# A change to a kernel

A Trainium2 kernel in Tile. Each change is traced through the code before it is run; then its result is given, and at the end why.

## The inputs

From the reference program:

~~~python
D_MODEL = 1024
BATCH = 1
SEQ = 256
DEPTH = 1
CHUNK = 64
Q_BLOCK = 128
EPS = 1e-6
FOX_HEADS = 4
FOX_DIM = 128
GDN_HEADS = 4
GDN_DK = 128
GDN_DV = 128
GDN_CONV = 4
SB_HEADS = 4
SB_DIM = 128
MEM_TOKENS = 256
MEM_HEADS = 4
MEM_DIM = 128
D_FF = 2816
FFN_CONV = 3
N_BRANCH = 3
FOX_W = FOX_HEADS * FOX_DIM
GDN_KW = GDN_HEADS * GDN_DK
GDN_VW = GDN_HEADS * GDN_DV
SB_W = SB_HEADS * SB_DIM
MEM_W = MEM_HEADS * MEM_DIM
IN_SPLITS = (
    FOX_W, FOX_W, FOX_W, FOX_HEADS,
    GDN_KW, GDN_KW, GDN_VW, GDN_HEADS, GDN_HEADS, GDN_VW,
    SB_W, SB_W, SB_W,
    N_BRANCH * D_MODEL,
)
N_IN = sum(IN_SPLITS)
D_MIX = D_MODEL
N_ATTN_HEADS = 8
ATTN_HEAD_DIM = 64
D_ATTN = N_ATTN_HEADS * ATTN_HEAD_DIM
D_POOL = D_MIX - D_ATTN
POOL_WINDOWS = (2, 4, 8, 16)
N_POOL_GROUPS = len(POOL_WINDOWS)
POOL_GROUP_DIM = D_POOL // N_POOL_GROUPS
D_IN = 3 * D_ATTN + D_POOL
MOBA_BLOCK = 256
MOBA_TOPK = 3
Q_CHUNK = 32
N_MEM = 256
XA_HEADS = 4
XA_HEAD_DIM = D_MODEL // XA_HEADS
def setup_inputs(seed=0):
    out = dict(first_inputs(seed))
    for name, value in second_inputs(seed + 1).items():
        if name != "x":
            out[name + "_2"] = value
    return out
def setup_inputs(seed=0):
    import zlib
    import numpy as np
    out = dict(_drawn_inputs(seed))
    spreads = {}
    factors = {'norm_mix': 3.277,
     'fox_qnorm': 8.0,
     'fox_knorm': 8.0,
     'gdn_onorm': 6.936,
     'gate_bias': 8.0,
     'norm_xq': 8.0,
     'norm_mem': 8.0,
     'mq_norm': 8.0,
     'mk_norm': 8.0,
     'norm_ffn': 12.602,
     'ffn_conv_b': 24.774,
     'ffn1_pre_g_2': 64.0,
     'ffn1_post_g_2': 64.0,
     'mix_pre_g_2': 48.081,
     'pool_scale_2': 56.432,
     'mix_post_g_2': 54.945,
     'xa_pre_g_2': 8.0,
     'mem_g_2': 6.633,
     'xa_post_g_2': 63.22,
     'ffn2_pre_g_2': 64.0,
     'ffn2_post_g_2': 64.0}
    for name, (base, spread) in spreads.items():
        noise = np.random.default_rng([zlib.crc32(name.encode()), seed]).standard_normal(out[name].shape)
        drawn = base * np.exp(spread * noise) if base else spread * noise
        out[name] = __import__('jax').numpy.asarray(drawn.astype(out[name].dtype))
    for name, factor in factors.items():
        out[name] = (out[name] * factor).astype(out[name].dtype)
    return out
~~~

## The kernel

This version passes the check below. Parts that the changes do not touch are left out, as marked.

~~~python
import numpy as np
import concourse.bass as bass
import concourse.tile as tile
from concourse import mybir
F32 = mybir.dt.float32
F32R = mybir.dt.float32r
AF = mybir.ActivationFunctionType
ALU = mybir.AluOpType
AX = mybir.AxisListType
PSUM = bass.MemoryType.PSUM
P = 128
T = 256
D = 1024
DFF = 2816
NFF = DFF // P
# ... lines 16 to 18 left out
LN_EXP = "natural_log_exp_and_others"
# ... lines 20 to 25 left out
VEC, NVEC = columns((
    ("eps1", 1), ("eps128", 1), ("eps4", 1), ("sgn", 1), ("rowbias", 1), ("alog", 1), ("norm_mix", 8),
    ("ones", P),
    ("norm_xq", 8), ("norm_mem", 8), ("norm_ffn", 8),
    ("ffn1_pre_g_2", 8), ("ffn1_post_g_2", 8), ("mix_pre_g_2", 8), ("mix_post_g_2", 8),
    ("xa_pre_g_2", 8), ("mem_g_2", 8), ("xa_post_g_2", 8), ("ffn2_pre_g_2", 8),
    ("ffn2_post_g_2", 8),
    ("gate_bias", 24), ("ffn_conv", 3 * 2 * NFF), ("ffn_conv_b", 2 * NFF), ("gdn_conv", 48),
# ... lines 34 to 43 left out
def const_tables():
# ... lines 45 to 66 left out
    inc = np.where(q <= r, 0.0, NEG)
    put("foxm", np.concatenate([inc, np.zeros((P, P)), inc], 1))
    rel0 = np.where(q <= r, q - r, NEG)
    put("alibi", np.concatenate([rel0, (q - r) - P, rel0], 1))
    t = np.arange(16)
    put("cnt", np.broadcast_to(np.stack([1.0 / np.minimum(t + 1, w) for w in (2, 4, 8, 16)])
# ... lines 73 to 85 stand in the diff
        self.pieces = []
        kper = 1024 // ncols
        k0 = 0
        for name, c, nk in loads:
            for ka in range(0, nk, kper):
                kb = min(nk, ka + kper)
                self.pieces.append({"src": (name, c, ka * ncols, kb * ncols), "k": (k0 + ka, k0 + kb)})
            k0 += nk
class Stream:
    def __init__(self, K):
        self.K = K
        self.threads = []
        self.pending = []
        self.ld = self.sp = 0
        self.pcs = []
    def spawn(self, gen):
        self.threads.append(gen)
        self.advance(gen)
# ... lines 104 to 113 left out
    def flush(self):
        while self.pending and (self.pending[0].ready is None or self.pending[0].ready()):
            j = self.pending.pop(0)
            j.done(j.ps)
    def set_jobs(self, jobs):
        self.pcs = [(j, p) for j in jobs for p in j.pieces]
    def split_to(self, n):
        while self.sp < min(n, len(self.pcs)):
            self.load_to(self.sp + 1)
            self.K.split_weight(self.pcs[self.sp][1])
            self.sp += 1
    def load_to(self, n):
        while self.ld < min(n, len(self.pcs)):
            self.K.load_weight(self.pcs[self.ld][1])
            self.ld += 1
    def run(self):
# ... lines 130 to 137 stand in the diff
            if pc is job.pieces[-1]:
                self.pending.append(job)
            self.flush()
            self.step()
        while self.threads or self.pending:
            self.step()
class Kern:
    def __init__(self, tc, pools, aps):
        self.tc = tc
        self.nc = tc.nc
        self.p = pools
        self.w = aps
        self.n = 0
    def nm(self, s):
        self.n += 1
        return f"{s}_{self.n}"
    def V(self, name, j=0):
        o, _ = VEC[name]
        return self.vec[:, o + j:o + j + 1]
# ... lines 157 to 162 left out
    def a4(self, dt=F32, tag="a4"):
        bufs = {"a4": 12, "g": 12, "sg": 2}[tag]
        return self.p["a"].tile([P, 4, T], dt, tag=tag, bufs=bufs, name=self.nm(tag))
    def g4(self):
        return self.a4(F32, "g")
    def s2(self):
        return self.p["s2"].tile([P, 2, T], F32, tag="s2", name=self.nm("s2"))
    def s1(self, tag="s1"):
        w = 16 + T if tag == "row" else T
        return self.p["s1"].tile([P, w], F32, tag=tag, name=self.nm(tag))
    def tiny(self, w):
        return self.p["tiny"].tile([P, w], F32, tag=f"tiny{w}", name=self.nm("tiny"))
# ... lines 175 to 180 left out
    def tt(self, out, a, b, op, eng=None):
        (eng or self.nc.vector).tensor_tensor(out, a, b, op=op)
    def table(self, name):
        self.nc.scalar.preload_act_table_set(name)
    def load_weight(self, pc):
        name, c, a, b = pc["src"]
        raw = self.p["raw"].tile([P, 1024], F32, tag="raw", name=self.nm("raw"))
        pc["raw"] = raw[:, :b - a]
        self.nc.sync.dma_start(pc["raw"], self.w[name][c][:, a:b])
    def split_weight(self, pc):
        _, _, a, b = pc["src"]
        m = b - a
        hi = self.p["wh"].tile([P, 1024], F32R, tag="wh", name=self.nm("wh"))[:, :m]
        lo = self.p["wl"].tile([P, 1024], F32R, tag="wl", name=self.nm("wl"))[:, :m]
        self.nc.scalar.activation(hi, pc["raw"], AF.Copy)
        self.nc.vector.tensor_tensor(lo, pc["raw"], hi.bitcast(F32), op=ALU.subtract)
        pc["hl"] = hi, lo
    def products(self, job, pc):
        nt = job.ncols // P if job.kind == "a" else 2
        if job.ps is None:
            job.ps = [self.pmm() for _ in range((nt + 1) // 2)]
        act = job.act()
        hi, lo = pc["hl"]
        ka, kb = pc["k"]
        for n in range(nt):
            out = job.ps[n // 2][:, n % 2, :]
            for k in range(ka, kb):
                xh, xl = act(k)
                if job.kind == "a":
                    s = (k - ka) * job.ncols + n * P
                    terms = ((hi[:, s:s + P], xh), (lo[:, s:s + P], xh), (hi[:, s:s + P], xl))
                else:
                    ts = slice(n * P, n * P + P)
                    s = slice((k - ka) * 256, (k - ka) * 256 + 256)
                    terms = ((xh[:, ts], hi[:, s]), (xh[:, ts], lo[:, s]), (xl[:, ts], hi[:, s]))
                for i, (a, b) in enumerate(terms):
                    self.mm(out, a, b, k == 0 and i == 0 and n % 2 == 0, k == job.nk - 1 and i == 2)
    def new_act(self, nk, tag="a4"):
        n4 = (nk + 3) // 4
        his = [self.a4(F32R, tag) for _ in range(n4)]
        los = [self.a4(F32R, tag) for _ in range(n4)]
# ... lines 222 to 236 stand in the diff
        nc = self.nc
        if st["last"] is not None:
            if st["acc"] is None:
                st["acc"] = st["last"]
            else:
                nc.gpsimd.tensor_tensor(st["acc"], st["acc"], st["last"], op=ALU.add)
        q = self.p["sq"].tile([P, 2, T], F32, tag="sq", name=self.nm("sq"))
        nc.scalar.activation(q, src, AF.Square)
        st["last"] = q
    def sq_rows(self, st, eps="eps1", scale=1.0 / D, urgent=False, col=False):
        nc = self.nc
        ps = self.pat()
        parts = []
        if urgent:
            for tl in (st["acc"], st["last"]):
                parts += [tl[:, 0, :], tl[:, 1, :]]
        else:
            nc.gpsimd.tensor_tensor(st["acc"], st["acc"], st["last"], op=ALU.add)
            one = self.s1()
            nc.gpsimd.tensor_tensor(one, st["acc"][:, 0, :], st["acc"][:, 1, :], op=ALU.add)
# ... lines 257 to 260 left out
        if col:
# ... lines 262 to 266 left out
        rb = self.p["rb"].tile([P, T + 2], F32, tag="rb", name=self.nm("rb"))
        nc.scalar.activation(rb[:, :w], ps[:, :w], AF.Ln, scale=scale, bias=self.V(eps))
        nc.scalar.activation(rb[:, :w], rb[:, :w], AF.Exp, scale=-0.5)
        return rb
    def headnorm(self, src, dst, g, scale, eps):
        nc = self.nc
        js = [slice(0, 2), slice(2, 4)]
        sqs = [self.s2() for _ in js]
        for j, q in zip(js, sqs):
            nc.scalar.activation(q, src[:, j, :], AF.Square)
        yield
        for j, q in zip(js, sqs):
# ... lines 279 to 281 left out
            nc.scalar.activation(r, ps.rearrange("p (a t) -> p a t", a=2), AF.Ln, scale=scale, bias=self.V(eps))
            nc.scalar.activation(r, r, AF.Exp, scale=-0.5)
            if g is None:
                nc.vector.tensor_tensor(dst[:, j, :], src[:, j, :], r, op=ALU.mult)
# ... lines 286 to 288 left out
    def rb2(self, rb, n=2):
        return rb[:, None, 0:T].to_broadcast([P, n, T])
    def softmax_pv(self, src, causal, scale, vs, outs):
# ... lines 292 to 303 left out
        for qb, o, w in segs:
            nc.scalar.activation(pr[:, o:o + w], src[:, o:o + w], AF.Exp, bias=mx[:, qb:qb + 1],
                                 scale=scale, accum_out=sm[:, qb:qb + 1])
# ... lines 307 to 344 left out
    ps = K.pat()
# ... lines 346 to 360 left out
    ps = K.pat()
# ... lines 362 to 366 left out
    nc.scalar.activation(e, e, AF.Exp, scale=-1.0)
# ... lines 368 to 383 left out
    ps = K.pat()
# ... lines 385 to 392 left out
def moba_pair(K, hp, q, k, v, y):
    nc = K.nc
    po = []
    def head(e):
        hh = 2 * hp + e
        hs = slice(64 * e, 64 * e + 64)
        ps = K.pat()
# ... lines 400 to 412 left out
    ps = K.pat()
# ... lines 414 to 424 left out
class Gdn:
    def __init__(self, K):
        self.K = K
        self.gated = False
    def rows(self, ps, rb):
        K, nc = self.K, self.K.nc
        R = slice(0, 68)
        v, e, c = K.s1("row")[:, :T], K.s1("row")[:, :T], K.s1("row")[:, :T]
        nc.vector.tensor_tensor(v[R], ps[R, 0, :], rb[R, :T], op=ALU.mult)
        b, m = K.tiny(1), K.tiny(1)
        nc.vector.tensor_tensor(b[R], K.V("rowbias")[R], K.V("sgn")[R], op=ALU.mult)
        nc.vector.tensor_scalar(v[R], v[R], K.V("sgn")[R], b[R], op0=ALU.mult, op1=ALU.add)
        nc.scalar.activation(m[R], K.V("alog")[R], AF.Exp)
        nc.vector.tensor_scalar(m[R], m[R], -1.0, None, op0=ALU.mult)
        nc.scalar.activation(e[R], v[R], AF.Abs)
        nc.scalar.activation(e[R], e[R], AF.Exp, scale=-1.0)
        nc.scalar.activation(e[R], e[R], AF.Ln, bias=1.0)
        nc.vector.scalar_tensor_tensor(v[R], v[R], 0.0, e[R], op0=ALU.max, op1=ALU.add)
        nc.vector.tensor_scalar(v[R], v[R], m[R], None, op0=ALU.mult)
        nc.vector.tensor_tensor_scan(c[R], K.C("rst")[R], v[R], 0.0, ALU.mult, ALU.add)
        self.cf = K.p["c"].tile([4, T], F32, name="cf")
        nc.vector.tensor_scalar(self.cf, c[0:4], -float(P) ** 0.5, None, op0=ALU.mult)
        tl = K.s1("row")[:, :T]
        G = slice(64, 68)
        c4 = c[G].rearrange("p (n c) -> p n c", n=4)
        nc.vector.tensor_tensor(tl[G].rearrange("p (n c) -> p n c", n=4),
                                c4[:, :, 63:64].to_broadcast([4, 4, 64]), c4, op=ALU.subtract)
        self.c, self.tl = c, tl
# ... lines 453 to 455 left out
    def gates(self):
        K, nc = self.K, self.K.nc
        c, tl, v8 = self.c, self.tl, self.v8
        ident = K.C("ident")
        pc = K.pat()
        for t in range(2):
            nc.tensor.transpose(pc[:, t * 128:t * 128 + 68], c[0:68, t * P:t * P + P], ident[0:68, 0:68])
            nc.tensor.transpose(pc[:, 256 + t * 128:256 + t * 128 + 4], tl[64:68, t * P:t * P + P],
                                ident[64:68, 64:68])
        cols = K.p["tiny"].tile([P, 4, 4, 2], F32, tag="cols", bufs=1, name=K.nm("cols"))
        pcv = pc.rearrange("p (a t m) -> p a m t", a=2, t=2)
        lb, gc, be, tail = (cols[:, i] for i in range(4))
# ... lines 468 to 470 left out
        nc.vector.tensor_tensor(be, lb, gc, op=ALU.add)
        ecol = K.p["tiny"].tile([P, 4, 4, 2], F32, tag="ecol", bufs=1, name=K.nm("ecol"))
# ... lines 473 to 480 left out
        self.egl = K.p["tiny"].tile([P, 4, 4], F32, tag="egl", bufs=1, name=K.nm("egl"))
        nc.scalar.activation(self.egl, pg[:, :16].rearrange("p (h n) -> p h n", h=4), AF.Exp)
        E, self.egB, Eb = K.g4(), K.g4(), K.g4()
        for j in range(2):
            hs = slice(2 * j, 2 * j + 2)
# ... lines 486 to 488 left out
            gcb = gc[:, hs, :].rearrange("p h t -> p (h t)")[:, :, None].to_broadcast([P, 4, P])
            nc.vector.tensor_tensor(v8(E[:, hs, :]), pg.rearrange("p (a m) -> p a m", a=4), gcb, op=ALU.subtract)
            nc.scalar.activation(self.egB[:, hs, :], pg.rearrange("p (a m) -> p a m", a=2), AF.Exp)
            nc.scalar.activation(E[:, hs, :], E[:, hs, :], AF.Abs)
            nc.scalar.activation(E[:, hs, :], E[:, hs, :], AF.Exp, scale=-1.0)
# ... lines 494 to 497 left out
            nc.scalar.activation(Eb[:, hs, :], pb.rearrange("p (a m) -> p a m", a=2), AF.Exp)
            nc.gpsimd.tensor_tensor(Eb[:, hs, :], Eb[:, hs, :], E[:, hs, :], op=ALU.mult)
# ... lines 500 to 502 left out
        Em, Eu = K.g4(), K.g4()
        nc.gpsimd.tensor_tensor(v8(Em), v8(E), cm("m1l"), op=ALU.mult)
        nc.gpsimd.tensor_tensor(v8(Em), v8(Em), ebb, op=ALU.mult)
        nc.gpsimd.tensor_tensor(v8(Eu), v8(Eb), cm("u1"), op=ALU.mult)
        nc.gpsimd.tensor_tensor(v8(E), v8(E), cm("uinc"), op=ALU.mult)
        self.Ec, self.Eb, self.Em, self.Eu = E, Eb, Em, Eu
# ... lines 509 to 521 stand in the diff
        ident = K.C("ident")
        while not self.gated:
            yield
        f2 = lambda a, j: a[:, 2 * j:2 * j + 2, :].rearrange("p a b -> p (a b)")
        kbe, ktail, vb = K.g4(), K.g4(), K.g4()
        kbe4, ktail4, vb4 = (a.rearrange("p h (t m) -> p h t m", t=2) for a in (kbe, ktail, vb))
        def tokens(src, t):
            pt = K.pat()
            for h in range(4):
                nc.tensor.transpose(pt[:, h * P:h * P + P], src[:, h, t * P:t * P + P], ident)
            p4 = pt.rearrange("p (h m) -> p h m", h=4)
            cb = lambda col: col[:, :, t:t + 1].to_broadcast([P, 4, P])
            if src is k:
                nc.vector.tensor_tensor(kbe4[:, :, t, :], p4, cb(self.ebe), op=ALU.mult)
                nc.vector.tensor_tensor(ktail4[:, :, t, :], p4, cb(self.etail), op=ALU.mult)
            else:
                nc.vector.tensor_tensor(vb4[:, :, t, :], p4, cb(self.eb), op=ALU.mult)
# ... lines 539 to 552 left out
        for j in range(2):
            pk, pq = K.pat(), K.pat()
            for i in range(4):
                h, t = 2 * j + i // 2, i % 2
                ts = slice(t * P, t * P + P)
# ... lines 558 to 564 left out
        nc.vector.tensor_tensor(v8(M), idb, v8(M), op=ALU.subtract)
        nc.vector.tensor_tensor(v8(MT), idb, v8(MT), op=ALU.subtract)
# ... lines 567 to 571 left out
        for s in (2, 4, 8, 16, 32):
# ... lines 573 to 593 left out
            me, mo = flat(halves(m8)[:, :, :, 0, :]), flat(halves(mt8)[:, :, :, 1, :])
# ... lines 595 to 651 left out
class Box:
    def __init__(self):
        self.v = None
    def ready(self):
        return self.v is not None
def model(K, aps):
    nc = K.nc
    p = K.p
    st = Stream(K)
    jobs = []
    x = p["x"].tile([P, 8, T], F32, tag="x", name="x")
    done = set()
    has = lambda *names: (lambda: all(n in done for n in names))
    def job(loads, ncols, act, cb, **kw):
        jobs.append(Job(loads, ncols, act, cb, **kw))
    def group(name, n, cb):
        left = [n]
        def f(ps, *a):
            cb(ps, *a)
            left[0] -= 1
            if left[0] == 0:
                done.add(name)
        return f
    def mark(gen, name, then=None):
        yield from gen
        done.add(name)
        if then:
            then()
    def fm(w, c0, n, act, rb, dst, name, k=8, **kw):
        g = group(name, n, lambda ps, j: K.tt(dst(2 * j), ps[0], K.rb2(rb.v), ALU.mult))
        for j in range(n):
            job([(w, c0 + j, k)], 256, lambda: act.v, lambda ps, j=j: g(ps, j), ready=rb.ready, **kw)
    def tm(w, c0, n, act, rb, dst, name, **kw):
        def put(ps, j):
            for t in range(2):
                nc.scalar.activation(dst(j)[:, t, :], ps[0][:, t, :], AF.Copy, scale=rb.v[:, T + t:T + t + 1])
        g = group(name, n, put)
        for j in range(n):
            job([(w, c0 + j, 8)], 256, lambda: act.v, lambda ps, j=j: g(ps, j), kind="b", ready=rb.ready, **kw)
    class Lazy:
        def __init__(self, make):
            self.make, self.t = make, None
        def __call__(self):
            if self.t is None:
                self.t = self.make()
            return self.t
    def pair_of(*lz):
        return lambda n: lz[n // 4]()[:, n % 4:n % 4 + 2, :]
    def tm_of(lz):
        return lambda j: lz().rearrange("p (t a) b -> p t (a b)", t=2)[:, :, 256 * j:256 * j + 256]
    def rows(sq, rb, wait=1, **kw):
# ... lines 703 to 714 stand in the diff
                xs = x[:, m:m + 2, :]
                K.tt(xs, xs, q, ALU.add)
                for e in range(2):
                    K.split(box["a"], m + e, x[:, m + e, :], K.V(gain, m + e))
                K.sq_add(sq, xs)
            left[0] -= 1
            if left[0] == 0:
                nact.v = box["a"]
# ... lines 723 to 756 stand in the diff
                nc.scalar.activation(f[m // 4]()[:, m % 4, :], ps[0][:, i, :], AF.Copy, scale=K.V(post_g, m))
            left[0] -= 1
# ... lines 759 to 765 stand in the diff
    xact, xrb, xsq = Box(), Box(), K.sq_begin()
    nc.sync.dma_start(K.vec[:, 0:NVEC0], aps["vec"][:, 0:NVEC0])
    K.table(LN_EXP)
    for j in range(2):
        nc.sync.dma_start(x[:, 2 * j:2 * j + 2, :], aps["xT"][:, 2 * j:2 * j + 2, :])
    xa = K.new_act(8)
    xact.v = xa
    def start_part(js):
        for j in js:
            for i in range(2):
# ... lines 776 to 789 stand in the diff
            yield
            yield from G.gates()
        st.spawn(th())
    job([("w_small", 0, 8)], 128, lambda: xact.v, small_in, ready=xrb.ready)
    for i in range(3):
        for j in range(2):
            job([("w_in", 2 * i + j, 8)], 256, lambda: xact.v, lambda ps, i=i, j=j: gdn_in(ps, i, j), ready=xrb.ready)
    sq_, sk_, sv_ = (Lazy(K.a4) for _ in range(3))
    yc, ya, yb = Box(), Box(), Box()
    def heads(fn, q, k, v, y, name, gap, tag="a4", pre=()):
        def th():
            for g in pre:
                yield from g()
            y.v = K.new_act(4, tag)
            vt = v().rearrange("p (t a) b -> p t (a b)", t=2)
            yield from stagger([fn(K, h, q(), k(), vt, y.v) for h in range(4)], gap)
        return mark(th(), name)
    def then(name, k, f):
        def th():
            while name not in done:
                yield
            f()
        return th()
    fm("w_in", 8, 2, xact, xrb, pair_of(sq_), "sq")
    fm("w_in", 10, 2, xact, xrb, pair_of(sk_), "sk")
    tm("w_in", 12, 2, xact, xrb, tm_of(sv_), "sv")
    def go_stick():
        nc.vector.tensor_scalar(sq_(), sq_(), P ** -0.5, None, op0=ALU.mult)
        st.spawn(heads(stick_head, sq_, sk_, sv_, yc, "stick", 2))
    sgb = {}
    def gates(b):
        sg = [Lazy(lambda: K.a4(tag="sg")) for _ in range(2)]
        sgb[b] = sg
        left = [4]
        dst = pair_of(*sg)
        def cb(ps, j):
            K.tt(dst(2 * j), ps[0], K.rb2(xrb.v), ALU.mult)
            left[0] -= 1
            if left[0] == 0:
                K.table("sigmoid_and_others")
# ... lines 830 to 836 stand in the diff
                K.table(LN_EXP)
                done.add(f"gate{b}")
        for j in range(4):
            job([("w_in", 20 + 4 * b + j, 8)], 256, lambda: xact.v, lambda ps, j=j: cb(ps, j))
    mixed = [Lazy(K.a4) for _ in range(2)]
    mact = Box()
    def mix(w, y, b, name, first, last):
        dm = pair_of(*mixed)
        left = [2]
        def cb(pss, c):
            if last and mact.v is None:
                mact.v = K.new_act(8)
            dg = pair_of(*sgb[b])
            for i in range(2):
                n = 4 * c + 2 * i
                if first:
                    K.tt(dm(n), pss[i], dg(n), ALU.mult)
                else:
                    t = K.s2()
                    K.tt(t, pss[i], dg(n), ALU.mult)
                    K.tt(dm(n), dm(n), t, ALU.add, None if last else nc.gpsimd)
                if last:
                    for e in range(2):
                        K.split(mact.v, n + e, dm(n)[:, e, :])
            left[0] -= 1
            if left[0] == 0:
                done.add("mixed" if last else "mix" + name)
        for c in range(2):
            job([(w, c, 4)], 512, lambda: y.v, lambda ps, c=c: cb(ps, c), need=has(name))
    gates(2)
    mix("w_oc", yc, 2, "stick", True, False)
    fq, fk, fv = (Lazy(K.a4) for _ in range(3))
    gz = Lazy(K.g4)
    fm("w_in", 14, 2, xact, xrb, pair_of(fq), "fq")
    fm("w_in", 16, 2, xact, xrb, pair_of(fk), "fk")
    tm("w_in", 18, 2, xact, xrb, tm_of(fv), "fv")
    class CF:
        pass
    def go_fox():
# ... lines 876 to 888 stand in the diff
            K.tt(O, O, gz(), ALU.mult)
            for h in range(4):
# ... lines 891 to 897 stand in the diff
            a = K.new_act(8, tag)
            s = K.sq_begin()
            for j in range(4):
                src = K.s2()
                nc.sync.dma_start(src, aps[name][:, 2 * j:2 * j + 2, :])
                for i in range(2):
                    K.split(a, 2 * j + i, src[:, i, :], K.V(gain, 2 * j + i))
                K.sq_add(s, src)
                yield
            act.v = a
            yield
            rb.v = K.sq_rows(s, col=True)
        return act, rb, th
    m1act, m1rb, m1load = load_mem("memT", "norm_mem", "g")
    m2act, m2rb, m2load = load_mem("memT_2", "mem_g_2", "a4")
    mk, mq, mv = Lazy(K.g4), Lazy(K.a4), Lazy(K.a4)
# ... lines 914 to 922 stand in the diff
    ym = Box()
    def go_mem():
        def th():
            yield from K.headnorm(mq(), mq(), K.V("mq_norm"), 1.0 / P, "eps1")
            while not ("mkn" in done and "mv" in done):
                yield
            ym.v = K.new_act(4)
            vt = mv().rearrange("p (t a) b -> p t (a b)", t=2)
# ... lines 931 to 949 stand in the diff
        def cb(ps, j):
# ... lines 951 to 988 stand in the diff
    q2, k2, v2 = (Lazy(K.g4) for _ in range(3))
    yact = Box()
    fm("w_in_2", 0, 2, act, rb, pair_of(q2), "q2", need=act.ready)
    fm("w_in_2", 2, 2, act, rb, pair_of(k2), "k2")
    tm("w_in_2", 4, 2, act, rb, tm_of(v2), "v2")
    pool_left = [2]
    def go_moba():
        nc.vector.tensor_scalar(q2(), q2(), 0.125, None, op0=ALU.mult)
        vt = v2().rearrange("p (t a) b -> p t (a b)", t=2)
        st.spawn(mark(stagger([moba_pair(K, hp, q2(), k2(), vt, yact.v) for hp in range(4)], 2), "moba"))
    def pool_unit(ps, j, r):
        tiles = []
        for i in range(2):
            g = 2 * j + i
            w = 2 << g
            cur = K.s1("row")
            nc.gpsimd.memset(cur[:, 0:16], 0.0)
            K.tt(cur[:, 16:], ps[0][:, i, :], r[:, 0:T], ALU.mult)
            pin = K.s1()
            nc.vector.tensor_copy(pin, cur[:, 16:])
            d = 1
            while d < w:
                nxt = K.s1("row")
                nc.gpsimd.memset(nxt[:, 0:16], 0.0)
                nc.gpsimd.tensor_tensor(nxt[:, 16:], cur[:, 16:], cur[:, 16 - d:16 + T - d], op=ALU.add)
# ... lines 1014 to 1016 left out
            dd = K.s1("row")
            nc.vector.tensor_tensor(dd[:, 0:16], cur[:, 16:32], cnt, op=ALU.mult)
            nc.vector.tensor_scalar(dd[:, 16:T], cur[:, 32:], 1.0 / w, None, op0=ALU.mult)
            nc.gpsimd.tensor_tensor(pin, dd[:, 0:T], pin, op=ALU.subtract)
# ... lines 1021 to 1023 left out
        for g, dd in tiles:
            pp = K.pat()
            K.mm(pp[:, :T], K.poolw[:, g, :], dd, True, True)
            y = K.s1("row")[:, :T]
            nc.scalar.activation(y, pp[:, :T], AF.Copy, scale=K.V("pool_scale_2", g))
            K.split(yact.v, 4 + g, y)
            yield
        pool_left[0] -= 1
        if pool_left[0] == 0:
            done.add("pool")
    def pool_cb(ps, j):
        st.spawn(pool_unit(ps, j, rb2.v))
    rb2 = rb
# ... lines 1037 to 1043 stand in the diff
    def go_xa():
        yx.v = K.new_act(8, "g")
        tq = lambda m: xq[m // 4]()[:, m % 4, :]
        tk = lambda m: xk[m // 4]()[:, m % 4, :]
# ... lines 1048 to 1056 stand in the diff
                yield
            f()
        st.threads.append(th())
# ... lines 1060 to 1070 stand in the diff
    watch(["v2"], go_moba)
    watch(["xq"], go_xa)
    st.set_jobs(jobs)
    st.load_to(1)
    start_part((0,))
    st.split_to(1)
    start_part((1,))
    for j in range(2, 4):
        nc.sync.dma_start(x[:, 2 * j:2 * j + 2, :], aps["xT"][:, 2 * j:2 * j + 2, :])
    st.load_to(2)
    nc.sync.dma_start(K.vec[:, NVEC0:], aps["vec"][:, NVEC0:])
    start_part((2, 3))
    st.split_to(2)
    for j in range(4):
        K.sq_add(xsq, x[:, 2 * j:2 * j + 2, :])
# ... lines 1086 to 1092 stand in the diff
    nc = tc.nc
    with ExitStack() as es:
        pool = lambda name, bufs, **kw: es.enter_context(tc.tile_pool(name=name, bufs=bufs, **kw))
        pools = {
            "x": pool("x", 1), "c": pool("c", 1), "a": pool("a", 12), "s2": pool("s2", 6), "s1": pool("s1", 3),
            "tiny": pool("tiny", 4), "sq": pool("sq", 2), "rb": pool("rb", 2),
            "wh": pool("wh", 4), "wl": pool("wl", 4), "raw": pool("raw", 4),
            "pmm": pool("pmm", 3, space=PSUM), "pat": pool("pat", 5, space=PSUM),
        }
        c = pools["c"]
        K = Kern(tc, pools, aps)
        K.vec = c.tile([P, NVEC], F32, name="vec")
        K.con = c.tile([P, NCON], F32, name="con")
        K.poolw = c.tile([P, 4, P], F32, name="poolw")
        K.ypad = c.tile([P, 4, 260], F32, name="ypad")
        with tc.manual_schedule():
            nc.gpsimd.memset(K.ypad[:, :, 0:4], 0.0)
            model(K, aps)
def pack(w, tiles, ncols, ksplit=None):
    kt = w.shape[0] // P
    w4 = w.reshape(kt, P, w.shape[1] // P, P)[:, :, tiles]
    npc = ncols // P
    nch = len(tiles) // npc
    w5 = w4.reshape(kt, P, nch, npc, P)
    out = np.ascontiguousarray(w5.transpose(2, 1, 0, 3, 4)).reshape(nch, P, kt * ncols)
    if ksplit is None:
        return out
    res = np.zeros((nch * len(ksplit), P, 2048), np.float32)
    for c in range(nch):
        k = 0
        for i, n in enumerate(ksplit):
            res[c * len(ksplit) + i, :, :n * ncols] = out[c, :, k * ncols:(k + n) * ncols]
            k += n
    return res
def layout(inp):
    a = {k: np.asarray(v) for k, v in inp.items()}
    out = {}
    def fm(v):
        return np.ascontiguousarray(v[0].T.reshape(8, P, T).transpose(1, 0, 2))
    out["xT"], out["memT"], out["memT_2"] = fm(a["x"]), fm(a["mem"]), fm(a["mem_2"])
# ... lines 1133 to 1148 left out
    for name in ("norm_mix", "norm_xq", "norm_mem", "norm_ffn", "ffn1_pre_g_2", "ffn1_post_g_2",
                 "mix_pre_g_2", "mix_post_g_2", "xa_pre_g_2", "mem_g_2", "xa_post_g_2", "ffn2_pre_g_2",
                 "ffn2_post_g_2", "gate_bias", "ffn_conv_b", "pool_scale_2", "fox_qnorm", "fox_knorm",
# ... lines 1152 to 1177 left out
def kernel(**inputs):
# ... lines 1179 to 1182 left out
    aps = {}
    for name, a in arrays.items():
        aps[name] = nc.dram_tensor(name, a.shape, mybir.dt.from_np(a.dtype), kind="ExternalInput").ap()
    aps["out"] = nc.dram_tensor("out_0_dram", (P, 8, T), F32, kind="ExternalOutput").ap()
# ... lines 1187 to 1191 left out
~~~

## The check

Each version is built for the chip and then run in the instruction-level simulator with its race detector on. The run must end, and the outputs must be finite and agree with the reference within bounds. A version can fail by a data race, a semaphore race, a deadlock, NaN or inf, wrong values, a read of memory that it has not written, or a refusal by the build. The simulator fills memory that was never written with NaN and refuses most reads of bytes that still belong to an earlier tile. Tile gives a tile its slot at its first write; tiles of one tag take their slots in the order in which the code first writes them, while other ready work may be reordered; a deadlock over slots is found when the kernel is built.

## Change 1, to the kernel above

~~~diff
--- before.py
+++ after.py
@@ -73,13 +73,14 @@
                                .astype(np.float32)[None], (P, 4, 16)))
     return c
 class Job:
-    def __init__(self, loads, ncols, act, done, kind="a", need=None, ready=None):
+    def __init__(self, loads, ncols, act, done, kind="a", need=None, full=None, ready=None):
         self.loads = loads
         self.ncols = ncols
         self.act = act
         self.done = done
         self.kind = kind
         self.need = need
+        self.full = full
         self.ready = ready
         self.ps = None
         self.nk = sum(n for _, _, n in loads)
@@ -130,8 +131,8 @@
         for i, (job, pc) in enumerate(self.pcs):
             self.split_to(i + SPLIT_AHEAD)
             self.load_to(i + LOAD_AHEAD)
-            if job.need is not None and pc is job.pieces[0]:
-                while not job.need():
+            for cond, at in ((job.need, job.pieces[0]), (job.full, job.pieces[-1])):
+                while cond is not None and pc is at and not cond():
                     assert self.threads, job.loads
                     self.step()
             self.K.products(job, pc)
@@ -222,15 +223,20 @@
         def act(k):
             return his[k // 4][:, k % 4, :], los[k // 4][:, k % 4, :]
         return act
-    def split(self, act, k, src, g=None, lo_eng=None):
-        nc = self.nc
+    def split_hi(self, act, k, src, g=None):
+        if g is None:
+            self.nc.scalar.activation(act(k)[0], src, AF.Copy)
+        else:
+            self.nc.scalar.activation(act(k)[0], src, AF.Copy, scale=g)
+    def split_lo(self, act, k, src, g=None, eng=None):
         hi, lo = act(k)
         if g is None:
-            nc.scalar.activation(hi, src, AF.Copy)
-            self.tt(lo, src, hi.bitcast(F32), ALU.subtract, lo_eng)
+            self.tt(lo, src, hi.bitcast(F32), ALU.subtract, eng)
         else:
-            nc.scalar.activation(hi, src, AF.Copy, scale=g)
-            nc.vector.scalar_tensor_tensor(lo, src, g, hi.bitcast(F32), op0=ALU.mult, op1=ALU.subtract)
+            self.nc.vector.scalar_tensor_tensor(lo, src, g, hi.bitcast(F32), op0=ALU.mult, op1=ALU.subtract)
+    def split(self, act, k, src, g=None, lo_eng=None):
+        self.split_hi(act, k, src, g)
+        self.split_lo(act, k, src, g, lo_eng)
     def sq_begin(self):
         return {"acc": None, "last": None}
     def sq_add(self, st, src):
@@ -509,13 +515,16 @@
         self.gated = True
     def conv(self, ypad, j, tap0, dst):
         K, nc = self.K, self.K.nc
+        hs = slice(2 * j, 2 * j + 2)
+        w = lambda h, i: K.V("gdn_conv", tap0 + h * 4 + i)
+        for h in (2 * j, 2 * j + 1):
+            nc.scalar.activation(dst[:, h, :], ypad[:, h, 4:260], AF.Copy, scale=w(h, 3))
+        yield
         for h in (2 * j, 2 * j + 1):
             o = dst[:, h, :]
-            w = lambda i: K.V("gdn_conv", tap0 + h * 4 + i)
-            nc.scalar.activation(o, ypad[:, h, 4:260], AF.Copy, scale=w(3))
             for i in (2, 1, 0):
-                nc.vector.scalar_tensor_tensor(o, ypad[:, h, 1 + i:257 + i], w(i), o, op0=ALU.mult, op1=ALU.add)
-        hs = slice(2 * j, 2 * j + 2)
+                nc.vector.scalar_tensor_tensor(o, ypad[:, h, 1 + i:257 + i], w(h, i), o, op0=ALU.mult, op1=ALU.add)
+        yield
         nc.scalar.activation(dst[:, hs, :], dst[:, hs, :], AF.Silu)
     def main(self, q, k, v):
         K, nc, v8 = self.K, self.K.nc, self.v8
@@ -703,12 +712,13 @@
         for _ in range(wait):
             yield
         rb.v = K.sq_rows(sq, **kw)
-    def residual(prefix, loads_of, n, ncols, act, gain, need=None, col=False, wait=1):
+    def residual(prefix, loads_of, n, ncols, act, gain, need=None, full=None, col=False, wait=4, spread=False):
         nact, rb, sq = Box(), Box(), K.sq_begin()
         box = {}
         left = [n]
         def cb(ps, j):
             if "a" not in box:
+                K.table(LN_EXP)
                 box["a"] = K.new_act(8)
             for i, q in enumerate(ps):
                 m = (ncols // P) * j + 2 * i
@@ -723,34 +733,50 @@
                 done.add(prefix)
                 st.spawn(rows(sq, rb, wait, col=col))
         for j in range(n):
-            job(loads_of(j), ncols, lambda: act.v, lambda ps, j=j: cb(ps, j), need=need)
+            job(loads_of(j), ncols, lambda: act.v, lambda ps, j=j: cb(ps, j), need=need, full=full)
         return nact, rb
-    def post(prefix, loads_of, act, post_g, half, next_gain, need=None, col=False, wait=1):
+    def post(prefix, loads_of, act, post_g, half, next_gain, need=None, full=None, col=False, wait=4, spread=False):
         nact, rb, sq = Box(), Box(), K.sq_begin()
         f = [Lazy(lambda: K.a4(tag="sg")) for _ in range(2)]
         left = [4]
         def chain():
-            K.table(LN_EXP)
-            yield
+            if spread:
+                yield
             r = K.sq_rows(sq, "eps4" if half else "eps1", (4.0 if half else 1.0) / D, urgent=True)
             a = K.new_act(8) if next_gain else None
             sq2 = K.sq_begin()
-            for n in range(4):
-                fs = f[n // 2]()[:, 2 * (n % 2):2 * (n % 2) + 2, :]
-                xs = x[:, 2 * n:2 * n + 2, :]
-                K.tt(fs, fs, K.rb2(r), ALU.mult)
-                K.tt(xs, xs, fs, ALU.add)
+            fs = lambda n: f[n // 2]()[:, 2 * (n % 2):2 * (n % 2) + 2, :]
+            xs = lambda n: x[:, 2 * n:2 * n + 2, :]
+            for n in (2, 3):
+                K.tt(fs(n), fs(n), K.rb2(r), ALU.mult, nc.gpsimd)
+            def update(n):
+                if n < 2:
+                    K.tt(fs(n), fs(n), K.rb2(r), ALU.mult)
+                K.tt(xs(n), xs(n), fs(n), ALU.add)
                 if next_gain:
                     for i in range(2):
-                        K.split(a, 2 * n + i, x[:, 2 * n + i, :], K.V(next_gain, 2 * n + i))
-                    K.sq_add(sq2, xs)
+                        K.split_hi(a, 2 * n + i, x[:, 2 * n + i, :], K.V(next_gain, 2 * n + i))
                 else:
-                    nc.sync.dma_start(aps["out"][:, 2 * n:2 * n + 2, :], xs)
+                    nc.sync.dma_start(aps["out"][:, 2 * n:2 * n + 2, :], xs(n))
+            def rest(n):
+                if next_gain:
+                    for i in range(2):
+                        K.split_lo(a, 2 * n + i, x[:, 2 * n + i, :], K.V(next_gain, 2 * n + i))
+                    K.sq_add(sq2, xs(n))
+            for n in range(4):
+                update(n)
+                if n > 0:
+                    rest(n - 1)
+                if spread:
+                    yield
+            rest(3)
             nact.v = a
             done.add(prefix)
             if next_gain:
                 yield from rows(sq2, rb, wait, col=col)
         def cb(ps, n):
+            if n == 0:
+                K.table(LN_EXP)
             K.sq_add(sq, ps[0])
             for i in range(2):
                 m = 2 * n + i
@@ -759,7 +785,7 @@
             if left[0] == 0:
                 st.spawn(chain())
         for n in range(4):
-            job(loads_of(n), 256, lambda: act.v, lambda ps, n=n: cb(ps, n), need=need)
+            job(loads_of(n), 256, lambda: act.v, lambda ps, n=n: cb(ps, n), need=need, full=full)
         return nact, rb
     def down_loads(w):
         return lambda n: [(w, 3 * n + i, nk) for i, nk in enumerate((8, 8, 6))]
@@ -776,14 +802,16 @@
                 K.split(xa, 2 * j + i, x[:, 2 * j + i, :], K.V("norm_mix", 2 * j + i))
     G = Gdn(K)
     gq, gk, gv = (Lazy(K.g4) for _ in range(3))
-    ngdn = [6]
     def gdn_in(ps, i, j):
         K.tt(K.ypad[:, 2 * j:2 * j + 2, 4:260], ps[0], K.rb2(xrb.v), ALU.mult)
-        G.conv(K.ypad, j, 16 * i, (gq, gk, gv)[i]())
-        ngdn[0] -= 1
-        if ngdn[0] == 0:
-            K.table(LN_EXP)
-            st.spawn(mark(G.main(gq(), gk(), gv()), "gdn"))
+        if i == 0 and j == 0:
+            K.table("silu_and_others")
+        def th():
+            yield from G.conv(K.ypad, j, 16 * i, (gq, gk, gv)[i]())
+            if i == 2 and j == 1:
+                K.table(LN_EXP)
+                st.spawn(mark(G.main(gq(), gk(), gv()), "gdn"))
+        st.spawn(th())
     def small_in(ps):
         G.rows(ps[0], xrb.v)
         def th():
@@ -830,7 +858,7 @@
                 for m in range(8):
                     s = sg[m // 4]()[:, m % 4, :]
                     nc.scalar.activation(s, s, AF.Sigmoid, bias=K.V("gate_bias", 8 * b + m))
-                if b == 1:
+                if b == 0:
                     gzs = K.g4()
                     nc.scalar.activation(gzs, gz(), AF.Sigmoid)
                     nc.gpsimd.tensor_tensor(gz(), gz(), gzs, op=ALU.mult)
@@ -876,13 +904,13 @@
         st.spawn(heads(lambda K, h, q, k, v, y: fox_head(K, h, q, k, v, G.cf, y), fq, fk, fv, ya, "fox", 1,
                        pre=(lambda: K.headnorm(fq(), fq(), K.V("fox_qnorm"), 1.0 / P, "eps1"),
                             lambda: K.headnorm(fk(), fk(), K.V("fox_knorm"), 1.0 / P, "eps1"))))
+    fm("w_in", 6, 2, xact, xrb, pair_of(gz), "gz")
     gates(0)
     mix("w_oa", ya, 0, "fox", False, False)
-    fm("w_in", 6, 2, xact, xrb, pair_of(gz), "gz")
     gates(1)
     def go_yb():
         def th():
-            while not ("gdn" in done and "gate1" in done):
+            while not ("gdn" in done and "gate0" in done):
                 yield
             O = G.O
             yb.v = K.new_act(4, "g")
@@ -891,7 +919,6 @@
                 K.split(yb.v, h, O[:, h, :])
             done.add("yb")
         st.spawn(th())
-    mix("w_ob", yb, 1, "yb", False, True)
     def load_mem(name, gain, tag):
         act, rb = Box(), Box()
         def th():
@@ -914,9 +941,20 @@
     def mem_k(n0, n, **kw):
         fm("w_mkv", n0, n, m1act, m1rb, lambda t: mk()[:, 2 * n0 + t:2 * n0 + t + 2, :], f"mk{n0}",
            need=m1act.ready, **kw)
+    xk = [Lazy(K.a4) for _ in range(2)]
+    xv = [Lazy(K.a4) for _ in range(2)]
+    def xa_kv(c):
+        if c < 4:
+            d = pair_of(*xk)
+            fm("xa_wkv_2", c, 1, m2act, m2rb, lambda t: d(2 * c), f"xkv{c}", need=m2act.ready)
+        else:
+            d = tm_of(xv[(c - 4) // 2])
+            tm("xa_wkv_2", c, 1, m2act, m2rb, lambda j: d(c % 2), f"xkv{c}", need=m2act.ready)
     mem_k(0, 1)
-    act, rb = residual("out", lambda j: [("w_out", j, 8)], 4, 256, mact, "norm_xq", need=has("mixed"), wait=2)
+    mix("w_ob", yb, 1, "yb", False, True)
     mem_k(1, 1)
+    act, rb = residual("out", lambda j: [("w_out", j, 8)], 4, 256, mact, "norm_xq", need=has("mixed"))
+    xa_kv(0)
     def go_mk():
         st.spawn(mark(K.headnorm(mk(), mk(), K.V("mk_norm"), 1.0 / P, "eps1"), "mkn"))
     fm("w_mq", 0, 2, act, rb, pair_of(mq), "mq", need=act.ready)
@@ -931,19 +969,9 @@
             yield from stagger([mem_head(K, h, mq(), mk(), vt, ym.v) for h in range(4)], 1)
         st.spawn(mark(th(), "mem"))
     tm("w_mkv", 2, 2, m1act, m1rb, tm_of(mv), "mv")
-    xk = [Lazy(K.a4) for _ in range(2)]
-    xv = [Lazy(K.a4) for _ in range(2)]
-    def xa_kv(c):
-        if c < 4:
-            d = pair_of(*xk)
-            fm("xa_wkv_2", c, 1, m2act, m2rb, lambda t: d(2 * c), f"xkv{c}", need=m2act.ready)
-        else:
-            d = tm_of(xv[(c - 4) // 2])
-            tm("xa_wkv_2", c, 1, m2act, m2rb, lambda j: d(c % 2), f"xkv{c}", need=m2act.ready)
-    xa_kv(0)
     xa_kv(1)
     xa_kv(2)
-    act, rb = residual("mo", lambda j: [("w_mo", j, 4)], 2, 512, ym, "norm_ffn", need=has("mem"), wait=2)
+    act, rb = residual("mo", lambda j: [("w_mo", j, 4)], 2, 512, ym, "norm_ffn", need=has("mem"))
     xa_kv(3)
     def ffn(w, act, rb, unit, name):
         h = Box()
@@ -951,38 +979,41 @@
             if h.v is None:
                 K.table("silu_and_others")
                 h.v = K.new_act(NFF, "g")
-            unit(ps[0], j, h.v, rb.v)
-        g = group(name, NFF, cb)
+            st.spawn(mark(unit(ps[0], j, h.v, rb.v), f"{name}{j}"))
         for j in range(NFF):
-            job([(w, j, 8)], 256, lambda: act.v, lambda ps, j=j: g(ps, j), need=act.ready, ready=rb.ready)
+            job([(w, j, 8)], 256, lambda: act.v, lambda ps, j=j: cb(ps, j), need=act.ready, ready=rb.ready)
         return h
     def conv_unit(ps, j, h, r):
         yp = K.ypad[:, 2 * (j % 2):2 * (j % 2) + 2, :]
         K.tt(yp[:, :, 4:260], ps, K.rb2(r), ALU.mult)
         u = K.s2()
+        w = lambda i, k: K.V("ffn_conv", (i * NFF + j) * 3 + k)
         for i in range(2):
-            w = lambda k: K.V("ffn_conv", (i * NFF + j) * 3 + k)
-            nc.scalar.activation(u[:, i, :], yp[:, i, 4:260], AF.Identity, scale=w(2),
+            nc.scalar.activation(u[:, i, :], yp[:, i, 4:260], AF.Identity, scale=w(i, 2),
                                  bias=K.V("ffn_conv_b", i * NFF + j))
+        yield
+        for i in range(2):
             for k in (1, 0):
-                nc.vector.scalar_tensor_tensor(u[:, i, :], yp[:, i, 2 + k:258 + k], w(k), u[:, i, :],
+                nc.vector.scalar_tensor_tensor(u[:, i, :], yp[:, i, 2 + k:258 + k], w(i, k), u[:, i, :],
                                                op0=ALU.mult, op1=ALU.add)
-        s = K.s1()
-        nc.scalar.activation(s, u[:, 0, :], AF.Silu)
-        nc.gpsimd.tensor_tensor(s, s, u[:, 1, :], op=ALU.mult)
-        K.split(h, j, s, lo_eng=nc.gpsimd)
+        yield
+        yield from gate_unit(u, j, h)
     def swiglu_unit(ps, j, h, r):
         u = K.s2()
         K.tt(u, ps, K.rb2(r), ALU.mult)
+        yield
+        yield from gate_unit(u, j, h)
+    def gate_unit(u, j, h):
         nc.scalar.activation(u[:, 0, :], u[:, 0, :], AF.Silu)
         nc.gpsimd.tensor_tensor(u[:, 0, :], u[:, 0, :], u[:, 1, :], op=ALU.mult)
+        yield
         K.split(h, j, u[:, 0, :], lo_eng=nc.gpsimd)
     h = ffn("w_up", act, rb, conv_unit, "up")
-    act, rb = residual("down", down_loads("w_down"), 4, 256, h, "ffn1_pre_g_2", need=has("up"), wait=2)
+    act, rb = residual("down", down_loads("w_down"), 4, 256, h, "ffn1_pre_g_2", need=has("up17"), full=has("up21"))
     xa_kv(4)
     h = ffn("ffn1_w_up_2", act, rb, swiglu_unit, "up1")
     act, rb = post("down1", down_loads("ffn1_w_down_2"), h, "ffn1_post_g_2", True, "mix_pre_g_2",
-                   need=has("up1"), col=True, wait=2)
+                   need=has("up117"), full=has("up121"), col=True, spread=True)
     xa_kv(5)
     xa_kv(6)
     xa_kv(7)
@@ -1037,7 +1068,7 @@
     for j in range(2):
         job([("w_in_2", 6 + j, 8)], 256, (lambda a: lambda: a.v)(act), lambda ps, j=j: pool_cb(ps, j))
     act, rb = post("out2", lambda n: [("w_out_2", n, 8)], yact, "mix_post_g_2", False, "xa_pre_g_2",
-                   need=has("moba", "pool"), wait=2)
+                   need=has("moba", "pool"))
     xq = [Lazy(K.g4) for _ in range(2)]
     yx = Box()
     fm("xa_wq_2", 0, 4, act, rb, pair_of(*xq), "xq", need=act.ready)
@@ -1048,9 +1079,9 @@
         tv = lambda hh: xv[hh // 2]().rearrange("p (t a) b -> p t (a b)", t=2)[:, :, 256 * (hh % 2):256 * (hh % 2) + 256]
         st.spawn(mark(stagger([xa_head(K, hh, tq, tk, tv, yx.v) for hh in range(4)], 1), "xa"))
     act, rb = post("xo", lambda n: [("xa_wo_2", n, 8)], yx, "xa_post_g_2", False, "ffn2_pre_g_2",
-                   need=has("xa"), wait=2)
+                   need=has("xa"))
     h = ffn("ffn2_w_up_2", act, rb, swiglu_unit, "up2")
-    post("down2", down_loads("ffn2_w_down_2"), h, "ffn2_post_g_2", True, None, need=has("up2"))
+    post("down2", down_loads("ffn2_w_down_2"), h, "ffn2_post_g_2", True, None, need=has("up217"), full=has("up221"))
     def watch(names, f):
         def th():
             while not all(n in done for n in names):
@@ -1060,11 +1091,10 @@
     watch(["sq", "sk", "sv"], go_stick)
     watch(["fq", "fk", "fv"], go_fox)
     watch(["mixfox"], lambda: st.spawn(m1load()))
+    watch(["gate1"], lambda: st.spawn(m2load()))
     go_yb()
     watch(["mk0", "mk1"], go_mk)
     watch(["mq"], go_mem)
-    watch(["mixed"], lambda: None)
-    watch(["mk1"], lambda: st.spawn(m2load()))
     def moba_alloc():
         yact.v = K.new_act(8, "g")
     watch(["q2"], moba_alloc)
@@ -1086,7 +1116,7 @@
     st.load_to(3)
     nc.sync.dma_start(K.con, aps["con"])
     nc.sync.dma_start(K.poolw, aps["pool_w"])
-    st.spawn(rows(xsq, xrb, 1, col=True))
+    st.spawn(rows(xsq, xrb, 3, col=True))
     st.run()
 def build(tc, aps):
     from contextlib import ExitStack
~~~

### Trace

1. Hunks in order.
 - Job and run: a second condition `full`, tested at the last piece.
 - `split` becomes `split_hi`/`split_lo`.
 - `conv` becomes a generator over `ypad`.
 - `residual`/`post`: wait 4, `spread`, two multiplies on gpsimd.
 - `gdn_in`: spawns the conv thread.
 - `gates`: the gz gate moves from b == 1 to b == 0. The gz job moves before `gates(0)`, and `mix("w_ob")` moves after `mem_k(0, 1)`.
 - `xa_kv(0)` moves directly after "out".
 - `ffn` units become threads with names such as "up17".
 - `m2load` is spawned on "gate1" instead of "mk1".
 - `rows` of x gets wait 3.
 - Shared resources: tags a4 (12), g (12), sg (2), s2 (6), sq (2), rb (2), pmm (3), and `K.ypad`.

2. `full`. The pieces of a down job cover k 0-4, 4-8, 8-12, 12-16, 16-20 and 20-22. Is piece 4 read before units 18 and 19 are split, since `need` names only up17? A conv unit ends three steps after its spawn, and each up job gives two steps. At the step following the spawn of unit 21, unit 20 has had three steps and ends. Unit 21 ends after the first two down pieces, so the operands of piece 4 are written earlier. The names also hold: "up1"+"7" equals "up17", but only after it was used; "up117", "up121", "up217" and "up221" are not produced early. Closed.

3. `ypad` in the conv threads. Can job (1,0) overwrite rows 0 and 1 before the taps of (0,0) are traced? `rows(xsq, xrb, 3)` yields at the spawn, after the small job, and after piece 1 of (0,0). The step after piece 2 sets xrb, with only small and (0,0) pending. The two pieces of (0,1) then give (0,0) its taps and its Silu, and (1,0) is two pieces further. In `conv_unit`, unit j+2 writes the same half four steps after unit j, and the taps come one step after the spawn. Closed.

4. Operands. The gpsimd multiplies `K.tt(fs(n), fs(n), K.rb2(r), ALU.mult, nc.gpsimd)` take f from tag sg and r from pool rb, both in SBUF. The Trainium skill's PSUM page bars GpSimd only from PSUM. Legal.

5. Tag a4 with the earlier m2load. At "gate1" the products of xact are all traced, so its 4 tiles go; `mixed` has 2, m2 takes 4, `mact` 4: ten. At the first "out" callback `mixed` is split away: mact 4 + m2 4 + new 4 = 12. xk[0] comes after the last product of mact, so it has a slot. At "mo": m2 4 + xk 2 + ym 2 + new 4 = 12. It fits.

6. Tag sq, 2 slots. Do m1load and m2load overlap? m1load ends five steps after its spawn, and the eight pieces of `gates(1)` come before "gate1". m2load ends about five steps later, before the "out" callbacks. Closed. In tag g, gz and mk come earlier than before; Gdn's allocations are partly left out, so that total cannot be formed.

7. Tag rb. `sq_rows` makes `rb = self.p["rb"].tile([P, T + 2], F32, tag="rb", ...)`, with `"rb": pool("rb", 2)`: two slots. The tiles, in order of first write after the change, are xrb, m1rb, m2rb, out's rb. Is the second-to-last still held when out's rb is written?
 - xrb: last read in the callbacks of `gates(1)`, by "gate1". Released then.
 - m1rb: written about five steps after "mixfox". Read by mk0, by mk1, and by `tm("w_mkv", 2, 2, m1act, m1rb, tm_of(mv), "mv")`, whose `put` uses `scale=rb.v[:, T + t:T + t + 1]`. Those jobs stand after `fm("w_mq", 0, 2, act, rb, ...)`.
 - m2rb: spawned by `watch(["gate1"], lambda: st.spawn(m2load()))`, written about five steps after gate1, during mem_k(0) or mix "w_ob". It takes the slot of xrb. Read by xa_kv(0) through xa_kv(7); xa_kv(5) to (7) come after down1.
 - out's rb: "out" ends after mix, mem_k(1) and four jobs of two pieces, which is after m2rb; rows add the wait of 4. Its first write is the Ln activation.
 So both slots are held when out's rb is first written.

8. Was this so in the kernel before? There m2load waited for "mk1", and mem_k(1) came after "out". m2load's step 0 follows mk1, and w_mq takes steps 1 to 4, with its evacuations traced by the last flush; m2rb comes at step 5. The old order is m1rb, out's rb, m2rb, and out's rb is no longer read by then. Two slots sufficed, so the constant agrees with the passing code. The removed `watch(["mk1"], ...)` carried exactly this ordering.

9. Can m1rb be released some other way? Out's Ln on ScalarE waits for the release of m1rb or m2rb. The releases need mv's `put`, also on ScalarE and later in the code; the Trainium skill's PSUM page states that ScalarE's queue is strict FIFO. Letting ready work go ahead does not open it: mq0 and mq1 hold two of the three pmm banks until `K.rb2(rb.v)` exists. mv0 can take the third, but mv1 needs a fourth, freed only by an evacuation of mq, which needs out's rb. m1rb's last reader is mv1. The cycle is out's rb → m1rb → mv1 → pmm → mq → out's rb. m2rb's release is later still, through xa_kv(7), which follows down1 and hence the mq results.

10. Weighing. The rb cycle holds on every schedule and is found at the build, ahead of any numeric comparison. The unseen g-tag total would at most add a failure of the same kind. The version is expected to stop on a deadlock over slots of tag rb.

Verdict before the run: it deadlocks (chance of passing: 5 in 100).

### Result

The version deadlocked.

~~~text
DeadlockException: Deadlock detected!
Tile rb_576_3997 (needed by I-3998, InstActivation from kernel.py::274) is waiting for a slot of tag 'rb' of pool 'rb' (bufs=2); all of that tag's slots are held by rb_456_3169, rb_509_3496.
Tile raw_583_4036 (needed by I-4037, InstDMACopy from kernel.py::190) is waiting for a slot of tag 'raw' of pool 'raw' (bufs=4); all of that tag's slots are held by raw_564_3902, raw_568_3933, raw_572_3965, raw_579_4004.
If the tiles on a line above must be live at the same time, raise bufs= for their tag or give some of them another tag.
  line 1217, in kernel: with tile.TileContext(nc) as tc:
~~~

## Trying a fix

Step 7 found this fault: `rb_576_3997`, needed by I-3998, fits the rb of "out", while `rb_456_3169` and `rb_509_3496` fit m1rb and m2rb in the 2 slots. The `raw` line likely follows from the stall. Three norms must live together, so a third slot keeps the early `m2load`.

~~~diff
--- before.py
+++ after.py
@@ -1126,5 +1126,5 @@
         pools = {
             "x": pool("x", 1), "c": pool("c", 1), "a": pool("a", 12), "s2": pool("s2", 6), "s1": pool("s1", 3),
-            "tiny": pool("tiny", 4), "sq": pool("sq", 2), "rb": pool("rb", 2),
+            "tiny": pool("tiny", 4), "sq": pool("sq", 2), "rb": pool("rb", 3),
             "wh": pool("wh", 4), "wl": pool("wl", 4), "raw": pool("raw", 4),
             "pmm": pool("pmm", 3, space=PSUM), "pat": pool("pat", 5, space=PSUM),
~~~

With three slots, the rb of "out" takes the one that xrb leaves, so mq evacuates and mv releases m1rb. Later m2rb keeps one slot through xa_kv(7), and the other two serve each residual or post. The extra slot costs 258 * 4 = 1032 bytes per partition before padding; the full SBUF total rests on left-out lines. A later deadlock, or a race in the new threads that this stop hid, remains the larger risk. Chance of passing: 77 in 100.

The patched version passed the check.

The run confirms that a third `rb` slot ends the deadlock and that nothing hidden behind it fails the check; the patched version was not run on a chip. The patch cures the fault and adds no order; it gives up SBUF space, and the early `m2load` stays. A tag of its own for the rb of `m2load` would be another place. The run does not report the SBUF total, which the forecast left open over left-out lines.

## Why change 1 failed

The rule that tiles of one tag share `bufs` slots is in the message. A tile waits there until all accessors of a holder are done, and an accessor that itself waits for the waiting write, by data or by its engine's order, cannot free it.

In the kernel before, `m2load` started after "mk1", and `mem_k(1, 1)` stood after "out". So the rb of "out" had had its last reader traced before m2rb was written.

On a chip. The build stops while the instructions are being ordered, so no program exists and nothing reaches a chip.

The trace in hindsight. Steps 7 to 9 decided it: three rb tiles live over two slots, with the last readers of both holders later in the code. The pmm part of step 9 is loose: a bank for mv1 is not "freed only by an evacuation of mq", since the `put` of mv0 frees its own bank too; but `mq` and `mv` are both of tag a4, so that `put`, the first write of `mv`, has to follow the first write of `mq`, which needs out's rb. The message lists no pmm tile. The ScalarE order closes the cycle, since the `put` calls of mv stand behind the waiting activation. The message confirms tag, waiting activation and two holders, though not which loads own them.

Step 8 says that the removed watch "carried exactly this ordering". It did so only with `mem_k(1, 1)` behind "out", and the change moves that call as well. With the old watch in the new order, m2rb would still be written before the rb of "out".

Step 6 left the g total open on omitted lines; the patched version, with the same g count, settles it.

To carry over. When work is moved earlier, list the tiles it writes in each tag and count those live together up to their last readers, including readers far down the job list. More of them than slots is a deadlock where the readers that would free a slot wait, by data or by their engine's order, for the write that waits.
